# A change to a kernel

A Trainium2 kernel in Tile. Each change is traced through the code before it is run; then its result is given, and at the end why.

## The inputs

From the reference program:

~~~python
D_MODEL = 1024
BATCH = 1
SEQ = 512
DEPTH = 2
CHUNK = 64
Q_BLOCK = 128
N_MEM = 256
N_A_LAYERS = DEPTH // 2
N_B_LAYERS = DEPTH - N_A_LAYERS
EPS = 1e-6
M_HEADS = 4
M_HEAD_DIM = D_MODEL // M_HEADS
M_WIDTH = M_HEADS * M_HEAD_DIM
CONV_W = 4
B_HEADS = 8
QK_NOPE = 128
QK_ROPE = 64
QK_HEAD = QK_NOPE + QK_ROPE
V_HEAD = 128
B_WIDTH = B_HEADS * V_HEAD
Q_LORA = 384
KV_LORA = 256
ROPE_THETA = 10000.0
MEM_HEADS = 4
MEM_HEAD_DIM = 128
MEM_WIDTH = MEM_HEADS * MEM_HEAD_DIM
A_IN = 2 * M_WIDTH + 3 * M_WIDTH + 2 * M_HEADS + 2 * MEM_WIDTH
B_IN = Q_LORA + B_WIDTH + 2 * MEM_WIDTH
A_MIX = M_WIDTH + MEM_WIDTH
B_MIX = B_WIDTH + MEM_WIDTH
kernel_name = "yoco_mlstm_mla_memory_trunk"
~~~

The reference program's inputs, by name, type and shape:

~~~text
x: float32 [1, 512, 1024]
mem: float32 [1, 256, 1024]
positions: int32 [1, 512]
a_norm: float32 [1, 1024]
a_w_in: float32 [1, 1024, 6152]
a_conv_w: float32 [1, 4, 2048]
a_conv_b: float32 [1, 2048]
a_ig_bias: float32 [1, 4]
a_fg_bias: float32 [1, 4]
a_h_norm: float32 [1, 1024]
a_w_out: float32 [1, 1536, 1024]
b_norm: float32 [1, 1024]
b_w_in: float32 [1, 1024, 2432]
b_q_lat_norm: float32 [1, 384]
b_w_q_up: float32 [1, 384, 1536]
b_q_gain: float32 [1, 192]
b_w_out: float32 [1, 1536, 1024]
kv_norm: float32 [1024]
w_kv_a: float32 [1024, 320]
kv_lat_norm: float32 [256]
w_kv_b: float32 [256, 2048]
k_gain: float32 [192]
mem_norm: float32 [1024]
mem_w_kv: float32 [2, 1024, 1024]
mem_q_gain: float32 [2, 128]
mem_k_gain: float32 [2, 128]
~~~

## The kernel

This version passes the check below. Parts that the changes do not touch are left out, as marked.

~~~python
from contextlib import ExitStack
import concourse.bass as bass
import concourse.tile as tile
from concourse import mybir
from concourse._compat import with_exitstack
from concourse.masks import make_identity
F32 = mybir.dt.float32
F32R = mybir.dt.float32r
I32 = mybir.dt.int32
BF16 = mybir.dt.bfloat16
AF = mybir.ActivationFunctionType
ALU = mybir.AluOpType
AX = mybir.AxisListType
P = 128
S = 512
NT = 4
D = 1024
KT = 8
NM = 256
EPS = 1e-6
_PV = {}
_n = 0
for _name, _w in (("an", 8), ("bn", 8), ("kvn", 8), ("mn", 8), ("cw", 64), ("cb", 16), ("hn", 8),
                  ("qlg", 3), ("kvlg", 2), ("mqg", 2), ("mkg", 2), ("qgn", 1), ("kgn", 1), ("gb", 1),
                  ("qgr", 64), ("kgr", 64), ("inv", 32)):
    _PV[_name] = _n
    _n += _w
NPV = _n
NS2 = 7
ROUND = 1.5 * 2.0 ** 23
TURN = (5.112087819725275e-08, 3.2437010161333668e-12, -2.4743378162384033e-05, -1.0299422801979132e-09)
TWO_PI = (6.283203125, -1.7881393432617188e-05, 6.357301909411278e-08)
PI = 3.1415925
def weave(main, side, n=1):
    for _ in main:
        for _ in range(n):
            next(side, None)
    for _ in side:
        pass
def chain(*gens):
    for g in gens:
        yield from g
def drain(g):
    for _ in g:
        pass
@with_exitstack
def trunk(ctx: ExitStack, tc: tile.TileContext, pv_d, pos_d, x_d, memT_d, wmem_d, wg_d, wa_d, woa_d,
          wkva_d, wql_d, wb_d, wkvb_d, wqup_d, wob_d, out_d):
    nc = tc.nc
    V, A, G, PE = nc.vector, nc.scalar, nc.gpsimd, nc.tensor
    cp = ctx.enter_context(tc.tile_pool(name="cp", bufs=1))
    wp = ctx.enter_context(tc.tile_pool(name="wp", bufs=1))
    sp = ctx.enter_context(tc.tile_pool(name="sp", bufs=1))
    dp = ctx.enter_context(tc.tile_pool(name="dp", bufs=1, space=bass.MemoryType.DRAM))
    pp = ctx.enter_context(tc.tile_pool(name="pp", bufs=1, space=bass.MemoryType.PSUM))
    cnt = [0]
    def nm(s):
        cnt[0] += 1
        return f"{s}_{cnt[0]}"
    def st(shape, tag, bufs=1, dt=F32):
        return sp.tile(shape, dt, tag=tag, bufs=bufs, name=nm(tag))
    def tiny(shape, dt=F32):
        return sp.tile(shape, dt, tag="tiny", bufs=40, name=nm("tiny"))
    def s2(shape=(P, 512)):
        return st(list(shape), "s2", NS2)
    def acc(shape=(P, 512)):
        return pp.tile(list(shape), F32, tag="acc", bufs=4, name=nm("acc"))
    def att(shape=(P, 512)):
        return pp.tile(list(shape), F32, tag="att", bufs=2, name=nm("att"))
    def tps(shape=(P, 512)):
        return pp.tile(list(shape), F32, tag="tp", bufs=2, name=nm("tp"))
    pv = cp.tile([P, NPV], F32, name="pv")
    pos = cp.tile([P, NT], I32, name="pos")
    ident = cp.tile([P, P], F32, name="ident")
    mhalf = cp.tile([P, 16], F32, name="mhalf")
    one = cp.tile([P, 1], F32, name="one")
# ... lines 77 to 79 left out
    warm = cp.tile([P, 1], F32, name="warm")
    A.activation(warm, one, AF.Exp)
    def col(name, i=0):
        o = _PV[name] + i
        return pv[:, o:o + 1]
    def split(hi, lo, src, scale=None):
        if scale is None:
            A.activation(hi, src, AF.Copy)
            V.tensor_tensor(out=lo, in0=src, in1=hi.bitcast(F32), op=ALU.subtract)
        else:
            A.activation(hi, src, AF.Identity, scale=scale)
            V.scalar_tensor_tensor(out=lo, in0=src, scalar=scale, in1=hi.bitcast(F32),
                                   op0=ALU.mult, op1=ALU.subtract)
    def load(src, nk, ncol, gain=None, pieces=1):
        n = nk * ncol
        raw = wp.tile([P, 1024], F32, tag="wr", bufs=2, name=nm("wr"))
        hi = wp.tile([P, 1024], F32R, tag="wh", bufs=2, name=nm("wh"))
        lo = wp.tile([P, 1024], F32R, tag="wl", bufs=2, name=nm("wl"))
        nc.sync.dma_start(raw[:, :n], src)
        r3 = raw[:, :n].rearrange("p (k c) -> p k c", k=nk)
        if gain is not None:
            G.tensor_tensor(out=r3, in0=r3, in1=gain.unsqueeze(2).broadcast_to([P, nk, ncol]), op=ALU.mult)
        for i in range(pieces):
            ps_ = slice(i * n // pieces, (i + 1) * n // pieces)
            split(hi[:, ps_], lo[:, ps_], raw[:, ps_])
        return (hi[:, :n].rearrange("p (k c) -> p k c", k=nk), lo[:, :n].rearrange("p (k c) -> p k c", k=nk))
    def prod(items, start, stop):
        left = {}
        for it in items:
            left[id(it[0])] = left.get(id(it[0]), 0) + 1
        seen = set()
        for ps, a_, w_, lhs in items:
            for x in a_:
                PE.matmul(ps, x if lhs else w_[0], w_[0] if lhs else x,
                          start=start and id(ps) not in seen, stop=False)
                seen.add(id(ps))
        for ps, a_, w_, lhs in items:
            left[id(ps)] -= 1
            PE.matmul(ps, a_[0] if lhs else w_[1], w_[1] if lhs else a_[0], start=False,
                      stop=stop and left[id(ps)] == 0)
    def prod_tok(pss, act, w, nk, k0, first, last, done=None):
        n = len(pss)
        step = 1 if last else 2
        for t0 in range(0, n, step):
# ... lines 124 to 127 left out
            if step == 2 or t0 % 2 == 1:
                yield
    def sub(pair, *idx):
        return (pair[0][idx], pair[1][idx])
    def rpow(out, ss, mul, add, n):
        t = tiny([P, n])
        G.tensor_scalar(t, ss, mul, add, op0=ALU.mult, op1=ALU.add)
        G.tensor_tensor(out=out, in0=t, in1=mhalf[:, :n], op=ALU.pow)
    def sqsum(src, accum, scale=1.0):
        j = st([P, 512], "junk", 1, BF16)
        A.activation(j[:, :src.shape[-1]], src, AF.Square, scale=scale, accum_out=accum)
    def proj_T(w, hT, ps):
        for k in range(0, KT, 4):
            prod([(ps, sub(hT, slice(None), j), sub(w, slice(None), j), False) for j in range(k, k + 4)],
                 k == 0, k == 4)
            yield
    def rows(hT, k, t):
        return sub(hT, slice(None), k, slice(t * P, (t + 1) * P))
    def silu2(out, src, t=None):
        t = s2() if t is None else t
        A.activation(t, src, AF.Tanh, scale=0.5)
        V.scalar_tensor_tensor(out=out, in0=t, scalar=1.0, in1=src, op0=ALU.add, op1=ALU.mult)
    rs_mem = cp.tile([P, 2], F32, name="rs_mem")
    gg = cp.tile([P, 3], F32, name="gg")
# ... lines 152 to 170 left out
        def tok(k, t):
            i = (slice(None), k % 4, slice(t * P, (t + 1) * P))
            return his[k // 4][i], los[k // 4][i]
# ... lines 174 to 182 left out
    def mem_kv(l, mT, mkT, mv, preload=None):
        for half in range(2):
# ... lines 185 to 188 left out
            if half == 0:
# ... lines 190 to 199 left out
                for t in range(2):
                    for h in range(4):
                        hs = slice(h * P, (h + 1) * P)
                        V.tensor_scalar(mks[t][:, hs], mks[t][:, hs], r[:, t, h:h + 1], None, op0=ALU.mult)
            else:
                for t in range(2):
                    A.activation(mv[:, t], pss[t], AF.Identity, scale=rs_mem[:, t:t + 1])
                for t in range(2):
                    tp = tps([P, 4, P])
                    for h in range(4):
                        PE.transpose(tp[:, h], mks[t][:, h * P:(h + 1) * P], ident)
                    A.activation(mkT[:, :, t * P:(t + 1) * P], tp, AF.Identity, scale=gg[:, l:l + 1])
    def mem_proj(w_d, hT, gain, tag, mu):
        mq = [st([P, 2, S], tag[0], tag[1]) for _ in range(4)]
        sz = mq[1::2]
        mq = mq[0::2]
        rq = st([P, NT, 4], "rq", 1)
        ss = tiny([P, NT, 4])
        mu.extend((mq, sz, rq))
        pss = [acc() for _ in range(NT)]
        for c in range(4):
            w = load(w_d[c], 2, 512, None if gain is None else pv[:, _PV[gain] + 2 * c:_PV[gain] + 2 * c + 2])
            yield from prod_tok(pss, lambda k, t: rows(hT, k, t), w, 2, 2 * c, c == 0, c == 3)
        qs = []
        for t in range(NT):
            q = s2()
            qs.append(q)
            A.activation(q, pss[t], AF.Copy)
            for h in range(4):
                sqsum(q[:, h * P:(h + 1) * P], ss[:, t, h:h + 1])
        rpow(rq.rearrange("p a b -> p (a b)"), ss.rearrange("p a b -> p (a b)"), 1.0, P * EPS, 16)
        for c in range(4):
            w = load(w_d[4 + c], KT, P, None if gain is None else pv[:, _PV[gain]:_PV[gain] + KT])
            ps = acc()
            yield from proj_T(w, hT, ps)
            silu2(sz[c // 2][:, c % 2], ps)
            tp = tps([P, 4, P])
            for h in range(4):
                PE.transpose(tp[:, h], qs[c][:, h * P:(h + 1) * P], ident)
            for j in range(2):
                V.tensor_copy(mq[j][:, :, c * P:(c + 1) * P], tp[:, 2 * j:2 * j + 2])
            yield
    def softmax_rows(ps, n, rq, ncol):
        mx = tiny([P, n])
        V.tensor_reduce(mx, ps, axis=AX.X, op=ALU.max)
        nb = tiny([P, n])
        V.scalar_tensor_tensor(out=nb, in0=mx, scalar=-1.0, in1=rq, op0=ALU.mult, op1=ALU.mult)
        pr = s2([P, 512])
        p3 = pr[:, :n * ncol].rearrange("p (a b) -> p a b", a=n)
        sm = tiny([P, n])
        for j in range(n):
            A.activation(p3[:, j], ps[:, j], AF.Exp, bias=nb[:, j:j + 1], scale=rq[:, j:j + 1],
                         accum_out=sm[:, j:j + 1])
        V.reciprocal(sm, sm)
        for j in range(n):
            V.tensor_scalar(p3[:, j], p3[:, j], sm[:, j:j + 1], None, op0=ALU.mult)
        return p3
    def gate_out(yT, row, ps, sz):
        y = s2()
        V.scalar_tensor_tensor(out=y, in0=ps, scalar=0.5, in1=sz, op0=ALU.mult, op1=ALU.mult)
        split(yT[0][:, row], yT[1][:, row], y)
    def mem_attn(mu, mkT, mv, yT):
        mq, sz, rq = mu
        prs, pTs = {}, {}
        def scores(h):
            prs[h] = []
            for j in range(2):
                ps = att([P, 2, 256])
                for t in range(2):
                    tt = 2 * j + t
                    PE.matmul(ps[:, t], mq[h // 2][:, h % 2, tt * P:(tt + 1) * P], mkT[:, h], start=True, stop=True)
                prs[h].append(softmax_rows(ps, 2, rq[:, 2 * j:2 * j + 2, h], 256))
        def trans(h):
            pT = st([P, 2, S], "s4", 2)
            for kt in range(2):
                tp = tps()
                for t in range(NT):
                    PE.transpose(tp[:, t * P:(t + 1) * P], prs[h][t // 2][:, t % 2, kt * P:(kt + 1) * P], ident)
                if kt == 0:
                    A.activation(pT[:, kt], tp, AF.Copy)
                else:
                    V.tensor_copy(pT[:, kt], tp)
            pTs[h] = pT
        def values(h):
            ps = att()
            for kt in range(2):
                PE.matmul(ps, mv[:, kt, h * P:(h + 1) * P], pTs[h][:, kt], start=kt == 0, stop=kt == 1)
            gate_out(yT, 8 + h, ps, sz[h // 2][:, h % 2])
        for i in range(6):
            if 0 <= i - 1 < 4:
                trans(i - 1)
            if i < 4:
                scores(i)
            if 0 <= i - 2 < 4:
                values(i - 2)
            yield
    def load_x(src, eng):
        xs = []
        for half in range(2):
            ts = []
            for j in range(2):
                t_ = st([P, 2, 512], "u4", 5)
                eng.dma_start(t_, src[j * 256:(j + 1) * 256, half * 512:(half + 1) * 512]
                              .rearrange("(t p) c -> p t c", p=P))
                ts += [t_[:, 0], t_[:, 1]]
            xs.append(ts)
        return xs
    def out_proj(w_d, yT, done):
        for half in range(2):
            pss = [acc() for _ in range(NT)]
            for c in range(6):
                w = load(w_d[half * 6 + c], 2, 512)
                yield from prod_tok(pss, lambda k, t: rows(yT, (8, 9, 10, 11, 0, 1, 2, 3, 4, 5, 6, 7)[k], t), w, 2, 2 * c,
                                    c == 0, c == 5, lambda t, ps: done(half, t, ps))
    A.dma_start(pv, pv_d)
    A.dma_start(pos, pos_d)
    tabs = cp.tile([P, 4, NT, 64], F32, name="tabs")
    def rope_tables():
# ... lines 318 to 325 left out
        def rnd(out, src, mag=1.0):
            V.tensor_scalar(out, src, ROUND * mag, ROUND * mag, op0=ALU.add, op1=ALU.subtract)
        def tt(out, x, y, op):
            V.tensor_tensor(out=out, in0=x, in1=y, op=op)
        def fma(out, x, c, y):
            V.scalar_tensor_tensor(out=out, in0=x, scalar=c, in1=y, op0=ALU.mult, op1=ALU.add)
# ... lines 332 to 335 left out
        V.tensor_scalar(t1, a0, TURN[0], None, op0=ALU.mult)
# ... lines 337 to 339 left out
        V.tensor_scalar(t1, a1, TURN[2], None, op0=ALU.mult)
# ... lines 341 to 346 left out
        def reduce():
            V.tensor_scalar(t1, r, 0.15915494309189535, None, op0=ALU.mult)
            rnd(t1, t1)
            for c in TWO_PI:
                fma(r, t1, -c, r)
# ... lines 352 to 360 left out
        cs = t2.rearrange("p (a b) -> p a b", a=NT)
        for i, gname in enumerate(("qgr", "kgr")):
            o = _PV[gname]
            g1 = pv[:, o:o + 32].unsqueeze(1).broadcast_to([P, NT, 32])
            g2 = pv[:, o + 32:o + 64].unsqueeze(1).broadcast_to([P, NT, 32])
            tt(tabs[:, 2 * i, :, 0:32], cs, g1, ALU.mult)
            tt(tabs[:, 2 * i, :, 32:64], cs, g2, ALU.mult)
            V.tensor_scalar(a1, t1, -1.0, None, op0=ALU.mult)
            tt(tabs[:, 2 * i + 1, :, 0:32], a1.rearrange("p (a b) -> p a b", a=NT), g2, ALU.mult)
            tt(tabs[:, 2 * i + 1, :, 32:64], sn, g1, ALU.mult)
    def new_mkv():
        return st([P, 4, NM], "mkT"), st([P, 2, 512], "mv")
    V.tensor_tensor(out=gg[:, 0:2], in0=pv[:, _PV["mqg"]:_PV["mqg"] + 2],
                    in1=pv[:, _PV["mkg"]:_PV["mkg"] + 2], op=ALU.mult)
    V.tensor_tensor(out=gg[:, 2:3], in0=col("qgn"), in1=col("kgn"), op=ALU.mult)
    pre = {}
    def early(q):
        if q < 2:
            pre[q] = load(wmem_d[0, q], 2, 512, pieces=2)
    mT, mnorm = load_memT(True, early)
    mkT, mv = new_mkv()
    hT = (st([P, KT, S], "hTh", 1, F32R), st([P, KT, S], "hTl", 1, F32R))
    yT = (st([P, 12, S], "yTh", 1, F32R), st([P, 12, S], "yTl", 1, F32R))
    def x_prep(xs, hT):
        rs = tiny([P, NT])
        sa = tiny([P, 2, NT])
# ... lines 387 to 394 left out
        V.tensor_tensor(out=sa[:, 0], in0=sa[:, 0], in1=sa[:, 1], op=ALU.add)
# ... lines 396 to 410 left out
    for _ in range(3):
        next(kv0)
    mnorm()
    next(xp)
    weave(kv0, xp)
    bcol = cp.tile([P, NT, 4, 4], F32, name="bcol")
    em = cp.tile([P, NT, 4], F32, name="em")
    m4 = st([P, S], "m4")
    def gates():
        w = load(wg_d, KT, 36)
        ps = acc([36, S])
        prod([(ps, sub(hT, slice(None), k), sub(w, slice(None), k), False) for k in range(KT)], True, True)
        gw = st([36, 2, S], "s4", 2)
        fr = gw[32:36, 0]
        e = gw[32:36, 1]
        A.activation(fr, ps[32:36], AF.Identity, bias=pv[32:36, _PV["gb"]:_PV["gb"] + 1])
        A.activation(e, fr, AF.Abs)
        A.activation(e, e, AF.Exp, scale=-1.0)
        A.activation(e, e, AF.Ln, bias=one[32:36])
        lf = s2([4, S])
        V.scalar_tensor_tensor(out=lf, in0=fr, scalar=0.0, in1=e, op0=ALU.min, op1=ALU.subtract)
# ... lines 432 to 437 left out
        V.tensor_tensor_scan(b, mask, lf, 0.0, op0=ALU.mult, op1=ALU.add)
        R = s2([P, S])
        V.memset(R, 0.0)
        V.tensor_tensor(out=R[0:4], in0=ir, in1=b, op=ALU.subtract)
        b3 = b.rearrange("p (a b) -> p a b", a=NT)
        T = tiny([4, 3, 4])
        V.tensor_copy(T[:, 0], b3[:, :, P - 1])
        V.tensor_tensor(out=T[:, 1, 0:3], in0=T[:, 0, 0:3], in1=T[:, 0, 1:4], op=ALU.add)
        V.tensor_tensor(out=T[:, 2, 0:2], in0=T[:, 1, 0:2], in1=T[:, 0, 2:4], op=ALU.add)
# ... lines 447 to 456 left out
        V.scalar_tensor_tensor(out=lf, in0=b, scalar=-1.0, in1=ir, op0=ALU.mult, op1=ALU.subtract)
        V.tensor_scalar(lf, lf, 85.0, None, op0=ALU.min)
        tp = tps([P, NT, P])
# ... lines 460 to 463 left out
        tp = tps([P, NT, 4])
# ... lines 465 to 469 left out
    def a_qk(h):
        i0 = 8 + 20 * (h // 2) + 12 * (h % 2)
        for name in "qk":
            heads[h][name] = st([P, 2, S], "qk", 4)
        for i in range(4):
            w = load(wa_d[i0 + i], KT, P)
            ps = acc()
            yield from proj_T(w, hT, ps)
            j = (8 if i >= 2 else 0) + 2 * h + i % 2
            raw = s2()
            A.activation(raw, ps, AF.Copy)
            u = s2()
            V.tensor_scalar(u, raw, col("cw", 48 + j), col("cb", j), op0=ALU.mult, op1=ALU.add)
            for d in range(1, 4):
                V.scalar_tensor_tensor(out=u[:, d:], in0=raw[:, :S - d], scalar=col("cw", (3 - d) * 16 + j),
                                       in1=u[:, d:], op0=ALU.mult, op1=ALU.add)
            silu2(heads[h]["qk"[i // 2]][:, i % 2], u, raw)
            yield
    def tok_proj(i0, evac):
        pss = [acc() for _ in range(NT)]
        for c in range(4):
            w = load(wa_d[i0 + c], 2, 512)
            yield from prod_tok(pss, lambda k, t: rows(hT, k, t), w, 2, 2 * c, c == 0, c == 3, evac)
    def a_v(pr):
        vs = []
        for j in range(2):
            v = st([P, NT, 258], "v", 2)
            G.memset(v[:, :, 256:258], 1.0)
            heads[2 * pr + j]["v"] = v
            vs.append(v)
        def evac(t, ps):
            for j in range(2):
                A.activation(vs[j][:, t, 0:256], ps[:, j * 256:(j + 1) * 256], AF.Copy)
        return tok_proj(12 + 20 * pr, evac)
    def a_oz(h):
        gt = st([P, NT, 256], ("gt", "z4")[h % 2])
        heads[h]["g"] = gt
        def evac(t, ps):
            th = s2()
            A.activation(th, ps, AF.Tanh, scale=0.5)
            V.scalar_tensor_tensor(out=th[:, 256:], in0=th[:, 256:], scalar=1.0, in1=ps[:, 256:],
                                   op0=ALU.add, op1=ALU.mult)
            V.scalar_tensor_tensor(out=gt[:, t], in0=th[:, :256], scalar=1.0, in1=th[:, 256:],
                                   op0=ALU.add, op1=ALU.mult)
        return tok_proj(8 + 20 * (h // 2) + (8, 16)[h % 2], evac)
    OFF = (0, 512, 896, 1152)
    def blk(c, i):
        o = OFF[c] + (i - c) * P
        return slice(o, o + P)
    def a_attn(h):
        q, k, v, gt = (heads[h][n] for n in "qkvg")
        mb = s2()
        G.partition_broadcast(mb, m4[32 * h:32 * h + 1, :])
        e = st([P, 1280], "e", 1)
        for c in range(NT):
            dg = e[:, blk(c, c)]
            G.tensor_scalar(dg, mb[:, c * P:(c + 1) * P], -1.0, bcol[:, c, 0, h:h + 1], op0=ALU.mult, op1=ALU.add)
            G.affine_select(dg, dg, pattern=[[1, P]], compare_op=ALU.is_ge, fill=-1.0e5, base=0,
                            channel_multiplier=-1)
            A.activation(dg, dg, AF.Exp)
            for i in range(c + 1, NT):
                A.activation(e[:, blk(c, i)], mb[:, i * P:(i + 1) * P], AF.Exp, bias=bcol[:, c, i - c, h:h + 1],
                             scale=-1.0)
        for c in range(NT):
            n = (NT - c) * P
            ps = att()
            for d in range(2):
                PE.matmul(ps[:, :n], k[:, d, c * P:(c + 1) * P], q[:, d, c * P:], start=d == 0, stop=d == 1)
            es = e[:, OFF[c]:OFF[c] + n]
            V.scalar_tensor_tensor(out=es, in0=ps[:, :n], scalar=1.0 / 64.0, in1=es, op0=ALU.mult, op1=ALU.mult)
            if c == 1:
                yield
        yield
        num = st([P, NT, 258], "s4", 2)
        ss = tiny([P, NT])
        for i in range(NT):
            ps = att()
            for c in range(i + 1):
                PE.matmul(ps[:, :258], e[:, blk(c, i)], v[:, c], start=c == 0, stop=c == i)
            A.activation(num[:, i], ps[:, :258], AF.Copy)
            sqsum(num[:, i, 0:256], ss[:, i:i + 1])
            if i == 1:
                yield
        den = tiny([P, NT])
        V.scalar_tensor_tensor(out=den, in0=num[:, :, 256], scalar=-1.0, in1=num[:, :, 256], op0=ALU.mult, op1=ALU.max)
        V.tensor_tensor(out=den, in0=den, in1=em[:, :, h], op=ALU.max)
        V.reciprocal(den, den)
        V.tensor_tensor(out=ss, in0=ss, in1=den, op=ALU.mult)
        V.tensor_tensor(out=ss, in0=ss, in1=den, op=ALU.mult)
        r = tiny([P, NT])
        rpow(r, ss, 1.0 / 256, EPS, NT)
        V.scalar_tensor_tensor(out=r, in0=den, scalar=0.25, in1=r, op0=ALU.mult, op1=ALU.mult)
        for i in range(NT):
            V.scalar_tensor_tensor(out=num[:, i, 0:256], in0=num[:, i, 0:256], scalar=r[:, i:i + 1], in1=gt[:, i],
                                   op0=ALU.mult, op1=ALU.mult)
        yield
        yield
        for d in range(2):
            tp = tps()
            for i in range(NT):
                PE.transpose(tp[:, i * P:(i + 1) * P], num[:, i, d * P:(d + 1) * P], ident)
            row = 2 * h + d
            split(yT[0][:, row], yT[1][:, row], tp, col("hn", row))
        yield
    mu = []
    drain(mem_proj(wa_d, hT, None, ("u4", 5), mu))
    weave(chain(a_qk(0), a_v(0), a_oz(0)), mem_attn(mu, mkT, mv, yT))
    rope_tables()
    weave(chain(a_qk(1), a_oz(1)), a_attn(0))
    weave(chain(a_qk(2), a_v(1), a_oz(2)), a_attn(1))
    weave(chain(a_qk(3), a_oz(3)), a_attn(2))
    x1 = []
    x1_d = dp.tile([S, D], F32, name="x1_d")
    ss1 = cp.tile([P, NT, 2], F32, name="ss1")
    def a_done(half, t, ps):
        V.tensor_tensor(out=x1[half][t], in0=ps, in1=x1[half][t], op=ALU.add)
        sqsum(x1[half][t], ss1[:, t, half:half + 1])
        nc.sync.dma_start(x1_d[t * P:(t + 1) * P, half * 512:(half + 1) * 512], x1[half][t])
    x1.extend(load_x(x_d, nc.sync))
    op = out_proj(woa_d, yT, a_done)
    at = a_attn(3)
    for _ in range(12):
        next(op)
        next(at, None)
    drain(at)
    mT, _ = load_memT(False)
    drain(op)
    mkT, mv = new_mkv()
    kv1 = mem_kv(1, mT, mkT, mv)
    hT = (st([P, KT, S], "hTh", 1, F32R), st([P, KT, S], "hTl", 1, F32R))
    yT = (st([P, 12, S], "yTh", 1, F32R), st([P, 12, S], "yTl", 1, F32R))
    def b_prep():
        for t in range(NT):
            s1 = tiny([P, 1])
            V.tensor_tensor(out=s1, in0=ss1[:, t, 0:1], in1=ss1[:, t, 1:2], op=ALU.add)
            rs = tiny([P, 1])
            rpow(rs, s1, 1.0 / D, EPS, 1)
            for half in range(2):
                xn = s2()
                V.tensor_scalar(xn, x1[half][t], rs, None, op0=ALU.mult)
                tp = tps([P, 4, P])
                for k in range(4):
                    PE.transpose(tp[:, k], xn[:, k * P:(k + 1) * P], ident)
                split(hT[0][:, half * 4:half * 4 + 4, t * P:(t + 1) * P],
                      hT[1][:, half * 4:half * 4 + 4, t * P:(t + 1) * P], tp)
            yield
    weave(kv1, b_prep())
    sspe = cp.tile([P, NT], F32, name="sspe")
    ckT = tuple([t_[:, k] for k in range(2)] for t_ in [st([P, 2, S], "u4", 5, F32R) for _ in range(2)])
    ql = [st([P, 2, S], "u4", 5, F32R) for _ in range(3)]
    qlT = ([ql[0][:, 0], ql[0][:, 1], ql[1][:, 0]], [ql[2][:, 0], ql[2][:, 1], ql[1][:, 1]])
    class Latent:
        def __init__(self, w_d, ncol, gain, n, dstT, gname):
            self.w_d, self.ncol, self.gain, self.n, self.dstT, self.gname = w_d, ncol, gain, n, dstT, gname
        def mm(self):
            self.pss = [acc() for _ in range(NT)]
            for c in range(4):
                w = load(self.w_d[c], 2, self.ncol, pv[:, _PV[self.gain] + 2 * c:_PV[self.gain] + 2 * c + 2])
                yield from prod_tok([ps[:, :self.ncol] for ps in self.pss], lambda k, t: rows(hT, k, t), w, 2, 2 * c,
                                    c == 0, c == 3)
        def evac(self):
            ss = tiny([P, NT])
            self.cs = []
            for t in range(NT):
                c_ = s2()
                self.cs.append(c_)
                A.activation(c_[:, :self.ncol], self.pss[t][:, :self.ncol], AF.Copy)
                sqsum(c_[:, :self.n], ss[:, t:t + 1])
                if self.ncol > self.n:
                    sqsum(c_[:, self.n:self.ncol], sspe[:, t:t + 1])
            r = tiny([P, NT])
            rpow(r, ss, 1.0 / self.n, EPS, NT)
            for t in range(NT):
                c_ = self.cs[t][:, :self.n]
                V.tensor_scalar(c_, c_, r[:, t:t + 1], None, op0=ALU.mult)
        def trans(self):
            for k in range(self.n // P):
                tp = tps()
                for t in range(NT):
                    PE.transpose(tp[:, t * P:(t + 1) * P], self.cs[t][:, k * P:(k + 1) * P], ident)
                split(self.dstT[0][k], self.dstT[1][k], tp, col(self.gname, k))
    lk = Latent(wkva_d, 320, "kvn", 256, ckT, "kvlg")
    lq = Latent(wql_d, 384, "bn", 384, qlT, "qlg")
    def rope(out, src, ti, tmp, tab):
        G.tensor_tensor(out=out, in0=src, in1=tab(2 * ti, 0, 64), op=ALU.mult)
        G.tensor_tensor(out=tmp[..., 0:32], in0=src[..., 32:64], in1=tab(2 * ti + 1, 0, 32), op=ALU.mult)
        G.tensor_tensor(out=tmp[..., 32:64], in0=src[..., 0:32], in1=tab(2 * ti + 1, 32, 64), op=ALU.mult)
        G.tensor_tensor(out=out, in0=out, in1=tmp, op=ALU.add)
    kb = st([P, NT, 64], "m4")
    drain(lk.mm())
    lk.evac()
    for t in range(NT):
        rope(kb[:, t], lk.cs[t][:, 256:320], 1, st([P, 64], "qt", 2), lambda i, a, b, t=t: tabs[:, i, t, a:b])
    drain(lq.mm())
    lk.trans()
    lq.evac()
    mu = []
    mp = mem_proj(wb_d, hT, "bn", ("qk", 4), mu)
    for _ in range(4):
        next(mp)
    lq.trans()
    drain(mp)
    pairs = {}
    def lat(c, k, t):
        return c[0][k][:, t * P:(t + 1) * P], c[1][k][:, t * P:(t + 1) * P]
    def b_z(p, c):
        sz = pairs[p]["z"]
        w = load(wb_d[8 + 2 * p + c], KT, P, pv[:, _PV["bn"]:_PV["bn"] + KT])
        ps = acc()
        yield from proj_T(w, hT, ps)
        silu2(sz[:, c], ps)
        yield
    def b_kv(p):
        d = pairs.setdefault(p, {})
        kns = st([P, NT, 256], "s4", 2)
        krs = s2([P, NT, P])
        d["v"] = vt = st([P, NT, 256], ("gt", "mkT")[p % 2])
        d["rr"] = st([P, 2, S], "v", 2)
        d["z"] = st([P, 2, S], ("z4", "mv")[p % 2])
        d["ks"] = kns, krs
        w = load(wkvb_d[p], 2, 512)
        for t in range(NT):
            ps = acc()
            prod([(ps, lat(ckT, k, t), sub(w, slice(None), k), True) for k in range(2)], True, True)
            V.tensor_copy(kns[:, t], ps[:, 0:256])
            A.activation(vt[:, t], ps[:, 256:512], AF.Copy)
            ss = tiny([P, 2])
            for h in range(2):
                sqsum(kns[:, t, h * P:(h + 1) * P], ss[:, h:h + 1])
            V.tensor_scalar(ss, ss, sspe[:, t:t + 1], None, op0=ALU.add)
            r2 = tiny([P, 2])
            rpow(r2, ss, 1.0 / 192, EPS, 2)
            for h in range(2):
                hs = slice(h * P, (h + 1) * P)
                V.tensor_scalar(kns[:, t, hs], kns[:, t, hs], r2[:, h:h + 1], None, op0=ALU.mult)
                G.tensor_scalar(krs[:, t, h * 64:(h + 1) * 64], kb[:, t], r2[:, h:h + 1], None, op0=ALU.mult)
            yield
    def b_kvT(p):
        d = pairs[p]
        kns, krs = d["ks"]
        d["kn"] = kn = st([P, 2, S], "qk", 4)
        for h in range(2):
            tp = tps()
            for t in range(NT):
                PE.transpose(tp[:, t * P:(t + 1) * P], kns[:, t, h * P:(h + 1) * P], ident)
            A.activation(kn[:, h], tp, AF.Identity, scale=gg[:, 2:3])
        tp = tps()
        for t in range(NT):
            PE.transpose(tp[:, t * P:(t + 1) * P], krs[:, t], ident)
        V.tensor_copy(d["rr"][:, 0], tp)
    def b_q(p):
        d = pairs[p]
        d["rq"] = rqp = st([P, NT, 2], "rqp", 2)
        w = load(wqup_d[p][:, 0:768], 2, 384), load(wqup_d[p][:, 768:1152], 1, 384)
        qns = st([P, NT, 256], "s4", 2)
        qrs = s2([P, NT, P])
        d["qs"] = qns, qrs
        ssq = tiny([P, NT, 2])
        for t in range(NT):
            ps = acc([P, 384])
            prod([(ps, lat(qlT, k, t), sub(w[k // 2], slice(None), k % 2), True) for k in range(3)], True, True)
            p3 = ps.rearrange("p (a b) -> p a b", a=2)
            V.tensor_copy(qns[:, t].rearrange("p (a b) -> p a b", a=2), p3[:, :, 0:P])
            qx = st([P, 2, 64], "qx", 2)
            A.activation(qx, p3[:, :, P:192], AF.Copy)
            for h in range(2):
                sqsum(p3[:, h], ssq[:, t, h:h + 1])
            rope(qrs[:, t].rearrange("p (a b) -> p a b", a=2), qx, 0, st([P, 2, 64], "qt", 2),
                 lambda i, a, b, t=t: tabs[:, i, t, a:b].unsqueeze(1).broadcast_to([P, 2, b - a]))
            yield
        rpow(rqp.rearrange("p a b -> p (a b)"), ssq.rearrange("p a b -> p (a b)"), 1.0, 192 * EPS, 8)
    def b_qT(p):
        d = pairs[p]
        qns, qrs = d["qs"]
        d["qn"] = qn = st([P, 2, S], "qk", 4)
        for h in range(2):
            tp = tps()
            for t in range(NT):
                PE.transpose(tp[:, t * P:(t + 1) * P], qns[:, t, h * P:(h + 1) * P], ident)
            V.tensor_copy(qn[:, h], tp)
        tp = tps()
        for t in range(NT):
            PE.transpose(tp[:, t * P:(t + 1) * P], qrs[:, t], ident)
        V.tensor_copy(d["rr"][:, 1], tp)
    def b_attn(p):
        kn, qn, rr, vt, sz, rqp = (pairs[p][n] for n in ("kn", "qn", "rr", "v", "z", "rq"))
        prs, pTs = {}, {}
        def scores(h, i):
            hr = slice(h * 64, (h + 1) * 64)
            n = (i + 1) * P
            qs = slice(i * P, (i + 1) * P)
            ps = att()
            PE.matmul(ps[:, :n], qn[:, h, qs], kn[:, h, :n], start=True, stop=False)
            PE.matmul(ps[:, :n], rr[hr, 1, qs], rr[hr, 0, :n], start=False, stop=True)
            V.memset(ps[0:64, n - 64:n], -1.0e30)
            prs[h, i] = softmax_rows(ps[:, :n].rearrange("p (a b) -> p a b", a=1), 1, rqp[:, i, h:h + 1], n)
        def trans(h, i):
            if i == 0:
                pTs[h] = st([P, 1280], "e", 1)
            tp = tps([P, NT, P])
            for c in range(i + 1):
                PE.transpose(tp[:, c], prs[h, i][:, 0, c * P:(c + 1) * P], ident)
            o = i * (i + 1) // 2
            dst = pTs[h].rearrange("p (a b) -> p a b", b=P)[:, o:o + i + 1]
            if i % 2:
                A.activation(dst, tp[:, :i + 1], AF.Copy)
            else:
                V.tensor_copy(dst, tp[:, :i + 1])
        def values(h):
            ps = att()
            for i in range(NT):
                for c in range(i + 1):
                    o = (i * (i + 1) // 2 + c) * P
                    PE.matmul(ps[:, i * P:(i + 1) * P], vt[:, c, h * P:(h + 1) * P], pTs[h][:, o:o + P],
                              start=c == 0, stop=c == i)
            gate_out(yT, 2 * p + h, ps, sz[:, h])
        units = [(h, i) for h in range(2) for i in (3, 2, 1, 0)]
        units = [(h, i) for h in range(2) for i in range(NT)]
        lag = 2
        for n in range(len(units) + lag + 1):
            if n < len(units):
                scores(*units[n])
            if 0 <= n - lag < len(units):
                trans(*units[n - lag])
            m = n - lag - 1
            if m >= 0 and m % 4 == 3:
                values(m // 4)
            yield
    def b_pair(p):
        yield from b_kv(p)
        z = b_z(p, 0)
        yield next(z)
        b_kvT(p)
        yield from z
        yield from b_q(p)
        z = b_z(p, 1)
        yield next(z)
        b_qT(p)
        yield from z
    weave(b_pair(0), mem_attn(mu, mkT, mv, yT))
    for p in range(1, 4):
        weave(b_pair(p), b_attn(p - 1))
    x1 = load_x(x1_d, nc.sync)
    def b_done(half, t, ps):
        o = s2()
        V.tensor_tensor(out=o, in0=ps, in1=x1[half][t], op=ALU.add)
        A.dma_start(out_d[t * P:(t + 1) * P, half * 512:(half + 1) * 512], o)
    weave(out_proj(wob_d, yT, b_done), b_attn(3), 2)
_OUTS = [((1, S, D), 'float32')]
def _pack(i):
    import numpy as np
    def c(a):
        return np.ascontiguousarray(a)
    def cols(v):
        v = np.asarray(v, dtype=np.float32).reshape(-1, P)
        return v.T
    def chunk(w, k0, nk, c0, nc_):
        b = w[k0 * P:(k0 + nk) * P, c0:c0 + nc_].reshape(nk, P, nc_)
        return b.transpose(1, 0, 2).reshape(P, nk * nc_)
# ... lines 829 to 834 left out
    def rep(v):
        return np.broadcast_to(v, (P, v.shape[0]))
# ... lines 837 to 845 left out
    r["x"] = c(f["x"][0])
    r["memT"] = c(f["mem"][0].T.reshape(KT, P, NM).transpose(1, 0, 2))
    r["wmem"] = c(np.stack([np.stack([chunk(f["mem_w_kv"][l], 2 * k, 2, half * 512, 512)
                                      for half in range(2) for k in range(4)]) for l in range(2)]))
    wa = f["a_w_in"][0]
    gp = np.zeros((D, 36), np.float32)
    gp[:, 0:4] = wa[:, 5120:5124]
    gp[:, 32:36] = wa[:, 5124:5128]
    r["wg"] = c(chunk(gp, 0, KT, 0, 36))
    ch = [chunk(wa, 2 * k, 2, 5128, 512) for k in range(4)]
    ch += [chunk(wa, 0, KT, 5640 + t * P, P) for t in range(4)]
    def qk(h):
        return [chunk(wa, 0, KT, base + h * 256 + t * P, P) for base in (0, 1024) for t in range(2)]
    def oz(h):
        w = np.concatenate([wa[:, 3072 + h * 256:3328 + h * 256], wa[:, 4096 + h * 256:4352 + h * 256]], axis=1)
        return [chunk(w, 2 * k, 2, 0, 512) for k in range(4)]
    for pr in range(2):
        ch += qk(2 * pr)
# ... lines 864 to 866 left out
    def wout(w):
        return c(np.stack([chunk(w, (8, 10, 0, 2, 4, 6)[cc], 2, half * 512, 512)
                           for half in range(2) for cc in range(6)]))
# ... lines 870 to 884 left out
def kernel(**inputs):
# ... lines 886 to 893 left out
    for name in ("pv", "pos", "x", "memT", "wmem", "wg", "wa", "woa", "wkva", "wql", "wb", "wkvb", "wqup",
# ... lines 895 to 897 left out
        args.append(nc.dram_tensor(f"in_{name}_dram", a.shape, _mybir.dt.from_np(a.dtype), kind="ExternalInput").ap())
    args.append(nc.dram_tensor("out_0_dram", (S, D), _mybir.dt.from_np(_np.dtype("float32")),
# ... lines 900 to 905 left out
~~~

## The check

Each version is built for the chip and then run in the instruction-level simulator with its race detector on. The run must end, and the outputs must be finite and agree with the reference within bounds. A version can fail by a data race, a semaphore race, a deadlock, NaN or inf, wrong values, a read of memory that it has not written, or a refusal by the build. The simulator fills memory that was never written with NaN and refuses most reads of bytes that still belong to an earlier tile. Tile gives a tile its slot at its first write; tiles of one tag take their slots in the order in which the code first writes them, while other ready work may be reordered; a deadlock over slots is found when the kernel is built.

## Change 1, to the kernel above

~~~diff
--- before.py
+++ after.py
@@ -26,7 +26,7 @@
     _PV[_name] = _n
     _n += _w
 NPV = _n
-NS2 = 7
+NS2 = 6
 ROUND = 1.5 * 2.0 ** 23
 TURN = (5.112087819725275e-08, 3.2437010161333668e-12, -2.4743378162384033e-05, -1.0299422801979132e-09)
 TWO_PI = (6.283203125, -1.7881393432617188e-05, 6.357301909411278e-08)
@@ -203,16 +203,16 @@
                         V.tensor_scalar(mks[t][:, hs], mks[t][:, hs], r[:, t, h:h + 1], None, op0=ALU.mult)
             else:
                 for t in range(2):
-                    A.activation(mv[:, t], pss[t], AF.Identity, scale=rs_mem[:, t:t + 1])
+                    split(mv[0][:, t], mv[1][:, t], pss[t], rs_mem[:, t:t + 1])
                 for t in range(2):
                     tp = tps([P, 4, P])
                     for h in range(4):
                         PE.transpose(tp[:, h], mks[t][:, h * P:(h + 1) * P], ident)
-                    A.activation(mkT[:, :, t * P:(t + 1) * P], tp, AF.Identity, scale=gg[:, l:l + 1])
+                    ts_ = slice(t * P, (t + 1) * P)
+                    split(mkT[0][:, :, ts_], mkT[1][:, :, ts_], tp, gg[:, l:l + 1])
     def mem_proj(w_d, hT, gain, tag, mu):
-        mq = [st([P, 2, S], tag[0], tag[1]) for _ in range(4)]
-        sz = mq[1::2]
-        mq = mq[0::2]
+        mq = [(st([P, 2, S], *tag[0], F32R), st([P, 2, S], *tag[1], F32R)) for _ in range(2)]
+        sz = [st([P, 2, S], *tag[0]) for _ in range(2)]
         rq = st([P, NT, 4], "rq", 1)
         ss = tiny([P, NT, 4])
         mu.extend((mq, sz, rq))
@@ -237,7 +237,7 @@
             for h in range(4):
                 PE.transpose(tp[:, h], qs[c][:, h * P:(h + 1) * P], ident)
             for j in range(2):
-                V.tensor_copy(mq[j][:, :, c * P:(c + 1) * P], tp[:, 2 * j:2 * j + 2])
+                split(mq[j][0][:, :, c * P:(c + 1) * P], mq[j][1][:, :, c * P:(c + 1) * P], tp[:, 2 * j:2 * j + 2])
             yield
     def softmax_rows(ps, n, rq, ncol):
         mx = tiny([P, n])
@@ -267,23 +267,21 @@
                 ps = att([P, 2, 256])
                 for t in range(2):
                     tt = 2 * j + t
-                    PE.matmul(ps[:, t], mq[h // 2][:, h % 2, tt * P:(tt + 1) * P], mkT[:, h], start=True, stop=True)
+                    prod([(ps[:, t], sub(mq[h // 2], slice(None), h % 2, slice(tt * P, (tt + 1) * P)),
+                           sub(mkT, slice(None), h), True)], True, True)
                 prs[h].append(softmax_rows(ps, 2, rq[:, 2 * j:2 * j + 2, h], 256))
         def trans(h):
-            pT = st([P, 2, S], "s4", 2)
+            pT = st([P, 2, S], "s4", 2, F32R), st([P, 2, S], ("gt", "z4")[h % 2], 1, F32R)
             for kt in range(2):
                 tp = tps()
                 for t in range(NT):
                     PE.transpose(tp[:, t * P:(t + 1) * P], prs[h][t // 2][:, t % 2, kt * P:(kt + 1) * P], ident)
-                if kt == 0:
-                    A.activation(pT[:, kt], tp, AF.Copy)
-                else:
-                    V.tensor_copy(pT[:, kt], tp)
+                split(pT[0][:, kt], pT[1][:, kt], tp)
             pTs[h] = pT
         def values(h):
             ps = att()
-            for kt in range(2):
-                PE.matmul(ps, mv[:, kt, h * P:(h + 1) * P], pTs[h][:, kt], start=kt == 0, stop=kt == 1)
+            prod([(ps, sub(pTs[h], slice(None), kt), sub(mv, slice(None), kt, slice(h * P, (h + 1) * P)), False)
+                  for kt in range(2)], True, True)
             gate_out(yT, 8 + h, ps, sz[h // 2][:, h % 2])
         for i in range(6):
             if 0 <= i - 1 < 4:
@@ -369,7 +367,8 @@
             tt(tabs[:, 2 * i + 1, :, 0:32], a1.rearrange("p (a b) -> p a b", a=NT), g2, ALU.mult)
             tt(tabs[:, 2 * i + 1, :, 32:64], sn, g1, ALU.mult)
     def new_mkv():
-        return st([P, 4, NM], "mkT"), st([P, 2, 512], "mv")
+        return ((st([P, 4, NM], "mkT", 1, F32R), st([P, 4, NM], "v", 2, F32R)),
+                (st([P, 2, 512], "mv", 1, F32R), st([P, 2, 512], "v", 2, F32R)))
     V.tensor_tensor(out=gg[:, 0:2], in0=pv[:, _PV["mqg"]:_PV["mqg"] + 2],
                     in1=pv[:, _PV["mkg"]:_PV["mkg"] + 2], op=ALU.mult)
     V.tensor_tensor(out=gg[:, 2:3], in0=col("qgn"), in1=col("kgn"), op=ALU.mult)
@@ -417,9 +416,17 @@
     em = cp.tile([P, NT, 4], F32, name="em")
     m4 = st([P, S], "m4")
     def gates():
-        w = load(wg_d, KT, 36)
-        ps = acc([36, S])
-        prod([(ps, sub(hT, slice(None), k), sub(w, slice(None), k), False) for k in range(KT)], True, True)
+        w = load(wg_d, KT, 8)
+        pg = acc([P, NT, 8])
+        gtk = st([P, NT, 36], "qk", 4)
+        G.memset(gtk, 0.0)
+        for t in range(NT):
+            prod([(pg[:, t], rows(hT, k, t), sub(w, slice(None), k), True) for k in range(KT)], True, True)
+        V.tensor_copy(gtk[:, :, 0:4], pg[:, :, 0:4])
+        V.tensor_copy(gtk[:, :, 32:36], pg[:, :, 4:8])
+        ps = tps([36, S])
+        for t in range(NT):
+            PE.transpose(ps[:, t * P:(t + 1) * P], gtk[:, t], ident)
         gw = st([36, 2, S], "s4", 2)
         fr = gw[32:36, 0]
         e = gw[32:36, 1]
@@ -493,14 +500,14 @@
     def a_v(pr):
         vs = []
         for j in range(2):
-            v = st([P, NT, 258], "v", 2)
-            G.memset(v[:, :, 256:258], 1.0)
+            v = st([P, NT, 258], "v", 2, F32R), st([P, NT, 256], "u4", 5, F32R)
+            G.memset(v[0][:, :, 256:258].bitcast(F32), 1.0)
             heads[2 * pr + j]["v"] = v
             vs.append(v)
         def evac(t, ps):
             for j in range(2):
-                A.activation(vs[j][:, t, 0:256], ps[:, j * 256:(j + 1) * 256], AF.Copy)
-        return tok_proj(12 + 20 * pr, evac)
+                split(vs[j][0][:, t, 0:256], vs[j][1][:, t], ps[:, j * 256:(j + 1) * 256])
+        yield from tok_proj(12 + 20 * pr, evac)
     def a_oz(h):
         gt = st([P, NT, 256], ("gt", "z4")[h % 2])
         heads[h]["g"] = gt
@@ -511,7 +518,7 @@
                                    op0=ALU.add, op1=ALU.mult)
             V.scalar_tensor_tensor(out=gt[:, t], in0=th[:, :256], scalar=1.0, in1=th[:, 256:],
                                    op0=ALU.add, op1=ALU.mult)
-        return tok_proj(8 + 20 * (h // 2) + (8, 16)[h % 2], evac)
+        yield from tok_proj(8 + 20 * (h // 2) + (8, 16)[h % 2], evac)
     OFF = (0, 512, 896, 1152)
     def blk(c, i):
         o = OFF[c] + (i - c) * P
@@ -520,23 +527,28 @@
         q, k, v, gt = (heads[h][n] for n in "qkvg")
         mb = s2()
         G.partition_broadcast(mb, m4[32 * h:32 * h + 1, :])
-        e = st([P, 1280], "e", 1)
-        for c in range(NT):
-            dg = e[:, blk(c, c)]
-            G.tensor_scalar(dg, mb[:, c * P:(c + 1) * P], -1.0, bcol[:, c, 0, h:h + 1], op0=ALU.mult, op1=ALU.add)
-            G.affine_select(dg, dg, pattern=[[1, P]], compare_op=ALU.is_ge, fill=-1.0e5, base=0,
-                            channel_multiplier=-1)
-            A.activation(dg, dg, AF.Exp)
-            for i in range(c + 1, NT):
-                A.activation(e[:, blk(c, i)], mb[:, i * P:(i + 1) * P], AF.Exp, bias=bcol[:, c, i - c, h:h + 1],
-                             scale=-1.0)
+        ph = st([P, 1280], "e", 1, F32R)
+        pl = st([P, 896], "u4", 5, F32R), st([P, 384], "u4", 5, F32R)
+        def low(c, i):
+            o = blk(c, i).start - (0 if c < 2 else 896)
+            return pl[c // 2][:, o:o + P]
         for c in range(NT):
             n = (NT - c) * P
+            e = s2()
+            G.tensor_scalar(e[:, :P], mb[:, c * P:(c + 1) * P], -1.0, bcol[:, c, 0, h:h + 1], op0=ALU.mult, op1=ALU.add)
+            G.affine_select(e[:, :P], e[:, :P], pattern=[[1, P]], compare_op=ALU.is_ge, fill=-1.0e5, base=0,
+                            channel_multiplier=-1)
+            A.activation(e[:, :P], e[:, :P], AF.Exp)
+            for i in range(c + 1, NT):
+                A.activation(e[:, (i - c) * P:(i - c + 1) * P], mb[:, i * P:(i + 1) * P], AF.Exp,
+                             bias=bcol[:, c, i - c, h:h + 1], scale=-1.0)
             ps = att()
             for d in range(2):
                 PE.matmul(ps[:, :n], k[:, d, c * P:(c + 1) * P], q[:, d, c * P:], start=d == 0, stop=d == 1)
-            es = e[:, OFF[c]:OFF[c] + n]
-            V.scalar_tensor_tensor(out=es, in0=ps[:, :n], scalar=1.0 / 64.0, in1=es, op0=ALU.mult, op1=ALU.mult)
+            V.scalar_tensor_tensor(out=e[:, :n], in0=ps[:, :n], scalar=1.0 / 64.0, in1=e[:, :n], op0=ALU.mult,
+                                   op1=ALU.mult)
+            o = OFF[c] - (0 if c < 2 else 896)
+            split(ph[:, OFF[c]:OFF[c] + n], pl[c // 2][:, o:o + n], e[:, :n])
             if c == 1:
                 yield
         yield
@@ -545,7 +557,9 @@
         for i in range(NT):
             ps = att()
             for c in range(i + 1):
-                PE.matmul(ps[:, :258], e[:, blk(c, i)], v[:, c], start=c == 0, stop=c == i)
+                PE.matmul(ps[:, :258], ph[:, blk(c, i)], v[0][:, c], start=c == 0, stop=False)
+                PE.matmul(ps[:, :258], low(c, i), v[0][:, c], start=False, stop=False)
+                PE.matmul(ps[:, :256], ph[:, blk(c, i)], v[1][:, c], start=False, stop=c == i)
             A.activation(num[:, i], ps[:, :258], AF.Copy)
             sqsum(num[:, i, 0:256], ss[:, i:i + 1])
             if i == 1:
@@ -572,7 +586,7 @@
             split(yT[0][:, row], yT[1][:, row], tp, col("hn", row))
         yield
     mu = []
-    drain(mem_proj(wa_d, hT, None, ("u4", 5), mu))
+    drain(mem_proj(wa_d, hT, None, (("u4", 5), ("qk", 4)), mu))
     weave(chain(a_qk(0), a_v(0), a_oz(0)), mem_attn(mu, mkT, mv, yT))
     rope_tables()
     weave(chain(a_qk(1), a_oz(1)), a_attn(0))
@@ -615,9 +629,12 @@
             yield
     weave(kv1, b_prep())
     sspe = cp.tile([P, NT], F32, name="sspe")
-    ckT = tuple([t_[:, k] for k in range(2)] for t_ in [st([P, 2, S], "u4", 5, F32R) for _ in range(2)])
-    ql = [st([P, 2, S], "u4", 5, F32R) for _ in range(3)]
-    qlT = ([ql[0][:, 0], ql[0][:, 1], ql[1][:, 0]], [ql[2][:, 0], ql[2][:, 1], ql[1][:, 1]])
+    ckT, qlT = [], []
+    def new_lat(n):
+        ts = [st([P, 2, S], "u4", 5, F32R) for _ in range(n)]
+        if n == 2:
+            return [[t_[:, k] for k in range(2)] for t_ in ts]
+        return [[ts[0][:, 0], ts[0][:, 1], ts[1][:, 0]], [ts[2][:, 0], ts[2][:, 1], ts[1][:, 1]]]
     class Latent:
         def __init__(self, w_d, ncol, gain, n, dstT, gname):
             self.w_d, self.ncol, self.gain, self.n, self.dstT, self.gname = w_d, ncol, gain, n, dstT, gname
@@ -643,6 +660,7 @@
                 c_ = self.cs[t][:, :self.n]
                 V.tensor_scalar(c_, c_, r[:, t:t + 1], None, op0=ALU.mult)
         def trans(self):
+            self.dstT.extend(new_lat(self.n // P))
             for k in range(self.n // P):
                 tp = tps()
                 for t in range(NT):
@@ -656,19 +674,22 @@
         G.tensor_tensor(out=tmp[..., 32:64], in0=src[..., 0:32], in1=tab(2 * ti + 1, 32, 64), op=ALU.mult)
         G.tensor_tensor(out=out, in0=out, in1=tmp, op=ALU.add)
     kb = st([P, NT, 64], "m4")
-    drain(lk.mm())
-    lk.evac()
-    for t in range(NT):
-        rope(kb[:, t], lk.cs[t][:, 256:320], 1, st([P, 64], "qt", 2), lambda i, a, b, t=t: tabs[:, i, t, a:b])
-    drain(lq.mm())
-    lk.trans()
-    lq.evac()
+    kl = cp.tile([P, 2, S], F32R, name="kl")
+    G.memset(kl[64:128, 0].bitcast(F32), 0.0)
+    G.memset(kl[0:64, 1].bitcast(F32), 0.0)
+    def latents():
+        yield from lk.mm()
+        lk.evac()
+        for t in range(NT):
+            rope(kb[:, t], lk.cs[t][:, 256:320], 1, st([P, 64], "qt", 2), lambda i, a, b, t=t: tabs[:, i, t, a:b])
+        yield from lq.mm()
+        lk.trans()
+        lq.evac()
+        yield
+        lq.trans()
     mu = []
-    mp = mem_proj(wb_d, hT, "bn", ("qk", 4), mu)
-    for _ in range(4):
-        next(mp)
-    lq.trans()
-    drain(mp)
+    drain(mem_proj(wb_d, hT, "bn", (("qk", 4), ("u4", 5)), mu))
+    weave(latents(), mem_attn(mu, mkT, mv, yT))
     pairs = {}
     def lat(c, k, t):
         return c[0][k][:, t * P:(t + 1) * P], c[1][k][:, t * P:(t + 1) * P]
@@ -684,7 +705,6 @@
         kns = st([P, NT, 256], "s4", 2)
         krs = s2([P, NT, P])
         d["v"] = vt = st([P, NT, 256], ("gt", "mkT")[p % 2])
-        d["rr"] = st([P, 2, S], "v", 2)
         d["z"] = st([P, 2, S], ("z4", "mv")[p % 2])
         d["ks"] = kns, krs
         w = load(wkvb_d[p], 2, 512)
@@ -707,16 +727,21 @@
     def b_kvT(p):
         d = pairs[p]
         kns, krs = d["ks"]
-        d["kn"] = kn = st([P, 2, S], "qk", 4)
+        d["kn"] = kn = st([P, 2, S], "qk", 4, F32R), st([P, 2, S], "qk", 4, F32R)
+        d["kh"] = kh = st([P, 2, S], "v", 2, F32R)
         for h in range(2):
             tp = tps()
             for t in range(NT):
                 PE.transpose(tp[:, t * P:(t + 1) * P], kns[:, t, h * P:(h + 1) * P], ident)
-            A.activation(kn[:, h], tp, AF.Identity, scale=gg[:, 2:3])
+            split(kn[0][:, h], kn[1][:, h], tp, gg[:, 2:3])
         tp = tps()
         for t in range(NT):
             PE.transpose(tp[:, t * P:(t + 1) * P], krs[:, t], ident)
-        V.tensor_copy(d["rr"][:, 0], tp)
+        for h in range(2):
+            hs = slice(h * 64, (h + 1) * 64)
+            A.activation(kh[hs, h], tp[hs], AF.Copy)
+            V.tensor_copy(kh[64 - h * 64:128 - h * 64, h], tp[hs])
+            V.tensor_tensor(out=kl[hs, h], in0=tp[hs], in1=kh[hs, h].bitcast(F32), op=ALU.subtract)
     def b_q(p):
         d = pairs[p]
         d["rq"] = rqp = st([P, NT, 2], "rqp", 2)
@@ -741,26 +766,32 @@
     def b_qT(p):
         d = pairs[p]
         qns, qrs = d["qs"]
-        d["qn"] = qn = st([P, 2, S], "qk", 4)
+        d["qn"] = qn = st([P, 2, S], "qk", 4, F32R), st([P, 2, S], "qk", 4, F32R)
+        d["qr"] = qr = st([P, 2, S], "v", 2, F32R)
         for h in range(2):
             tp = tps()
             for t in range(NT):
                 PE.transpose(tp[:, t * P:(t + 1) * P], qns[:, t, h * P:(h + 1) * P], ident)
-            V.tensor_copy(qn[:, h], tp)
+            split(qn[0][:, h], qn[1][:, h], tp)
         tp = tps()
         for t in range(NT):
             PE.transpose(tp[:, t * P:(t + 1) * P], qrs[:, t], ident)
-        V.tensor_copy(d["rr"][:, 1], tp)
+        for h in range(2):
+            hs = slice(h * 64, (h + 1) * 64)
+            A.activation(qr[hs, h], tp[hs], AF.Copy)
+            V.tensor_tensor(out=qr[64 - h * 64:128 - h * 64, h], in0=tp[hs], in1=qr[hs, h].bitcast(F32),
+                            op=ALU.subtract)
     def b_attn(p):
-        kn, qn, rr, vt, sz, rqp = (pairs[p][n] for n in ("kn", "qn", "rr", "v", "z", "rq"))
+        kn, qn, kh, qr, vt, sz, rqp = (pairs[p][n] for n in ("kn", "qn", "kh", "qr", "v", "z", "rq"))
         prs, pTs = {}, {}
         def scores(h, i):
-            hr = slice(h * 64, (h + 1) * 64)
             n = (i + 1) * P
+            m = max(n, 256)
             qs = slice(i * P, (i + 1) * P)
             ps = att()
-            PE.matmul(ps[:, :n], qn[:, h, qs], kn[:, h, :n], start=True, stop=False)
-            PE.matmul(ps[:, :n], rr[hr, 1, qs], rr[hr, 0, :n], start=False, stop=True)
+            prod([(ps[:, :m], sub(qn, slice(None), h, qs), sub(kn, slice(None), h, slice(0, m)), True)], True, False)
+            PE.matmul(ps[:, :m], qr[:, h, qs], kh[:, h, :m], start=False, stop=False)
+            PE.matmul(ps[:, :m], qr[:, h, qs], kl[:, h, :m], start=False, stop=True)
             V.memset(ps[0:64, n - 64:n], -1.0e30)
             prs[h, i] = softmax_rows(ps[:, :n].rearrange("p (a b) -> p a b", a=1), 1, rqp[:, i, h:h + 1], n)
         def trans(h, i):
@@ -797,16 +828,14 @@
             yield
     def b_pair(p):
         yield from b_kv(p)
-        z = b_z(p, 0)
-        yield next(z)
-        b_kvT(p)
-        yield from z
+        yield from b_z(p, 0)
         yield from b_q(p)
         z = b_z(p, 1)
         yield next(z)
+        b_kvT(p)
         b_qT(p)
         yield from z
-    weave(b_pair(0), mem_attn(mu, mkT, mv, yT))
+    drain(b_pair(0))
     for p in range(1, 4):
         weave(b_pair(p), b_attn(p - 1))
     x1 = load_x(x1_d, nc.sync)
@@ -848,10 +877,7 @@
     r["wmem"] = c(np.stack([np.stack([chunk(f["mem_w_kv"][l], 2 * k, 2, half * 512, 512)
                                       for half in range(2) for k in range(4)]) for l in range(2)]))
     wa = f["a_w_in"][0]
-    gp = np.zeros((D, 36), np.float32)
-    gp[:, 0:4] = wa[:, 5120:5124]
-    gp[:, 32:36] = wa[:, 5124:5128]
-    r["wg"] = c(chunk(gp, 0, KT, 0, 36))
+    r["wg"] = c(chunk(wa, 0, KT, 5120, 8))
     ch = [chunk(wa, 2 * k, 2, 5128, 512) for k in range(4)]
     ch += [chunk(wa, 0, KT, 5640 + t * P, P) for t in range(4)]
     def qk(h):
~~~

### Trace

1. The hunks, in order.
- `NS2 = 6`: tag "s2" loses one slot.
- `mem_kv`: `mv` and `mkT` become hi/lo pairs written by `split`.
- `mem_proj`: `mq` becomes two hi/lo pairs on two tags, and `sz` two tiles on the first tag. The copy of `tp` becomes a `split`.
- `mem_attn`: matmuls go through `prod`; the low half of `pT` takes "gt"/"z4".
- `new_mkv`: low halves take the two "v" slots.
- `gates`: a token-major projection into `pg` [P, NT, 8], then `gtk` ("qk"), then transposes into a `tps` tile.
- `a_v`, `a_oz`: lazy generators; `v` gets a low half in "u4".
- `a_attn`: `e` becomes "s2" pieces; `ph` in "e", `pl` in two "u4" tiles, three matmuls per block.
- Latents: `new_lat` allocates late; `latents()` is woven with `mem_attn`; a new constant tile `kl`.
- `b_kvT`, `b_qT`, `b_attn`: pairs `kn`, `qn` (four "qk"), `kh`, `qr` (two "v"); `b_pair` is reordered.
- `_pack`: `wg` becomes columns 5120 to 5127.

2. "s2" with six slots. `b_pair` before `b_kvT` yields 4 (`b_kv`) + 3 (`b_z`) + 4 (`b_q`) + 1 = 12 times, and `b_attn` has 8 + 2 + 1 = 11 trips. At trip 7, which falls after the first `b_q` token, live tiles are `krs`, `qrs` and probabilities 5, 6, 7: five. At trip 6 they are `krs`, two probabilities after `trans`, and `y`: four. `mem_proj` holds four `qs` plus the Tanh scratch: five. The layer-B latent tiles `lk.cs` number four; could `mem_attn` need three more beside them? `lk.mm` yields eight times before `lk.evac`, and `mem_attn` has six trips, so it has ended. The scratch of `gates` and `x_prep` is partly left out, so their sums cannot be formed.

3. "v" and "u4" in layer A. `mkT[1]` and `mv[1]` hold both "v" slots until `mem_attn` ends. `a_qk(0)` yields 4 × 3 = 12 times, so the six trips end before `a_v(0)` writes `G.memset(v[0][:, :, 256:258].bitcast(F32), 1.0)`. The lazy `yield from tok_proj` is what puts that allocation late. "u4" holds `mq` hi 2 and `sz` 2, freed by then; later two low values plus `pl` 2 make four of five. `a_v(1)` follows the 12 yields of `a_qk(2)`, by which time the six yields of `a_attn(1)` are over. No cycle here.

4. "qk", "gt", "z4" and "s4". Layer A: `mq` lo 2 plus `a_qk(0)`'s 2 make four. Layer B: `mq` hi 2 and `sz` 2 make four, freed with `mem_attn`. For pair p the four tiles `kn`, `qn` are written first after 12 trips offered to `b_attn(p - 1)`, which needs 11, so its last `scores` precedes them in code. `kns` and `qns` both live until `b_kvT`/`b_qT`: exactly two "s4" slots. `trans(2)` on trip 3 reuses "gt" after `values(0)` on trip 2. The latent tiles need 2 + 3 = 5 "u4" slots, after `mq` lo has ended. These counts close.

5. `a_attn` indexing. `OFF = (0, 512, 896, 1152)`; `pl[0]` has 896 columns for c = 0, 1 and `pl[1]` 384 for c = 2, 3. For c = 2, `OFF[2] - 896` = 0, n = 256; for c = 3, 1152 - 896 = 256, n = 128, ending at 384. `low(3, 3)` reads 256 to 384. Columns 256 and 257 of `ps` receive `ph` and `low` times ones. Does the absent `stop` on those two columns matter? The Trainium skill's PSUM page says `last_mm` has no observable effect, so the data are right.

6. Rope operands. `qr[:, h]` holds hi at partitions `hs` and lo at the other 64; `kh[:, h]` holds hi in both halves; `kl[:, h]` holds lo at `hs` and zero elsewhere by the two `G.memset` lines, `kl[64:128, 0]` and `kl[0:64, 1]`. Then `qr`·`kh` gives qhi·khi + qlo·khi, and `qr`·`kl` gives qhi·klo. Every byte is written before `scores` reads. With m = 256 for i = 0 the extra columns 128 to 255 of `kn` and `kh` are written too, and only `:n` is read out.

7. `prod` in its new callers. It identifies an accumulation by Python object: `start=start and id(ps) not in seen`, then `seen.add(id(ps))`. `proj_T` passes one `ps` name for all k, and so do `b_kv` and `values`. `mem_attn` scores passes `ps[:, t]` and `b_attn` passes `ps[:, :m]`, each in a one-item list, so one start each: right.

8. `gates`: `prod([(pg[:, t], rows(hT, k, t), sub(w, slice(None), k), True) for k in range(KT)], True, True)`. The expression `pg[:, t]` is evaluated inside the comprehension, once for each k. Could the eight items share an id? Each slicing builds an access pattern, and the list keeps all eight alive, so no id is reused; a shared id would need the slicing to return a cached object, which nothing printed does. So `seen` misses for every k.

9. By hand for t = 0. k = 0: hi of `hT` times `w[0]` with start=True, then lo with start=False. k = 1: id is new, so start=True again on the same eight columns. By the Trainium skill's PSUM page, such a matmul clears the bits of the bank and overwrites its output. The k = 0 sum is lost. The same at k = 2 to 7. After the first loop `pg[:, 0]` holds only the k = 7 product. The second loop, all start=False, adds hi times `w[1]` for all eight k, which are only rounding remainders.

10. Does a later line restore the other seven tiles? `V.tensor_copy(gtk[:, :, 0:4], pg[:, :, 0:4])` and the copy to 32:36 read `pg` as it stands. The zeroed `gtk` is transposed to 36 rows, and `fr` is read from `ps[32:36]`. The contraction thus covers 128 of D = 1024 inputs. The values are finite: bits and data of `pg` were written by those matmuls. Starts for t = 1 to 3 clear bits, not data, so data of t = 0 stay.

11. The `_pack` hunk agrees with the new layout: columns 0:4 are 5120:5124 and 4:8 are 5124:5128, `load(wg_d, KT, 8)` takes 64 columns. The gates then feed `bcol`, `em` and `m4`, which weight every block of `a_attn`. Both input and forget gates are wrong for all four heads, and the layer's output goes through `x1` into everything after.

12. Forecast. Slots and ownership close as counted, apart from the unseen scratch. The restart in `gates` is certain on every schedule, so disagreement with the reference is expected. Remaining doubt: whether the gate biases dominate enough to stay in bounds.

Verdict before the run: it gives wrong values (chance of passing: 8 in 100).

### Result

The version deadlocked.

~~~text
DeadlockException: Deadlock detected!
Tile u4_564_3201 (needed by I-3217, InstTensorTensor from kernel.py::88) is waiting for a slot of tag 'u4' of pool 'sp' (bufs=5); all of that tag's slots are held by u4_439_2444, u4_551_3168, u4_552_3170, u4_553_3172, u4_554_3174.
Tile att_583_3318 (needed by I-3319, InstMatmult from kernel.py::560) is waiting for a slot of tag 'att' of pool 'pp' (bufs=2); all of that tag's slots are held by att_579_3289, att_581_3296.
Tile wh_624_3575 (needed by I-3578, InstActivation from kernel.py::87) is waiting for a slot of tag 'wh' of pool 'wp' (bufs=2); all of that tag's slots are held by wh_602_3467, wh_621_3545.
Tile acc_616_3540 (needed by I-3550, InstMatmult from kernel.py::113) is waiting for a slot of tag 'acc' of pool 'pp' (bufs=4); all of that tag's slots are held by acc_555_3176, acc_556_3177, acc_557_3178, acc_558_3179.
Tile wr_629_3634 (needed by I-3637, InstDMACopy from kernel.py::98) is waiting for a slot of tag 'wr' of pool 'wp' (bufs=2); all of that tag's slots are held by wr_623_3574, wr_626_3604.
If the tiles on a line above must be live at the same time, raise bufs= for their tag or give some of them another tag.
  line 927, in kernel: with _tile.TileContext(nc, schedule_with_timeline_sim=True) as tc:
~~~

## Trying a fix

The deadlock's root is line 1: u4_564 is `pl[0]` of `a_attn(3)`, wanted by the low write in `split`. Its five holders are u4_439, the low `v` of head 3, and u4_551 to u4_554, the four tiles of `load_x`. Those four live until `b_prep`, after `drain(at)`, so 1 + 4 + 2 = 7 exceeds 5. att_583 (line 2) needs matmuls that read `pl`; the acc, wh and wr lines are the stalled output projection behind it. The change's `pl` line set this off; step 3 left `load_x` out. A repair must take both `pl` tiles of head 3 off "u4". "qk" has two slots free once head 2 is scored, each wide enough for 896. The deadlock hid steps 8 and 9: in `gates` each `pg[:, t]` is a fresh object for `prod`. One view per `t` mends it.

~~~diff
--- before.py
+++ after.py
@@ -422,5 +422,6 @@
         G.memset(gtk, 0.0)
         for t in range(NT):
-            prod([(pg[:, t], rows(hT, k, t), sub(w, slice(None), k), True) for k in range(KT)], True, True)
+            pgt = pg[:, t]
+            prod([(pgt, rows(hT, k, t), sub(w, slice(None), k), True) for k in range(KT)], True, True)
         V.tensor_copy(gtk[:, :, 0:4], pg[:, :, 0:4])
         V.tensor_copy(gtk[:, :, 32:36], pg[:, :, 4:8])
@@ -529,5 +530,6 @@
         G.partition_broadcast(mb, m4[32 * h:32 * h + 1, :])
         ph = st([P, 1280], "e", 1, F32R)
-        pl = st([P, 896], "u4", 5, F32R), st([P, 384], "u4", 5, F32R)
+        pt = ("qk", 4) if h == 3 else ("u4", 5)
+        pl = st([P, 896], *pt, F32R), st([P, 384], *pt, F32R)
         def low(c, i):
             o = blk(c, i).start - (0 if c < 2 else 896)
~~~

In `a_attn(3)` "u4" now holds 1 + 4 = 5 and "qk" holds q, k and two `pl` tiles, four of four. Both are free before `mem_proj` of layer B writes them. No tag grows, so no space is added. With one view per `t`, `prod` starts each gate sum once. Left-out lines of `load_memT` and `mem_kv` could still want a slot, and a numeric fault may yet show; passing looks likelier than not. Chance of passing: 80 in 100.

The patched version passed the check.

The run passed, which bears out the count of seven tiles for five slots. The patch cures the deadlock for the check and keeps the change's low halves; the patched version was not run on a chip. It gives up the two "qk" slots that stood spare during head 3, so `pl` there waits for head 2's q and k. The try's "A repair must take both `pl` tiles of head 3 off "u4"" is too strong: by the message's own advice, two more "u4" slots, where space allows, or another tag for any two of the seven tiles would also make the count fit. No run tested the `gates` hunk alone, so that fault stays likely, not shown.

## Why change 1 failed

A slot is freed only by its tile's last use. So when all slots of a tag are held and a further tile is wanted, at least one holder must be able to reach its last use without work that waits for that further tile. The x tiles wait for `a_done`, whose sums end with `yT` rows 6 and 7, and only `a_attn(3)` writes those. Before the change `a_attn` used no "u4" and `v` had no low half, so x held four of five slots.

The second rule is from `prod`: in a call with `start` true a sum starts once per Python object, so all items of one sum in that call must share one view.

On a chip. The build stops while the instructions are being ordered, so no program exists and nothing reaches a chip.

The trace in hindsight. Step 3 went wrong: "later two low values plus `pl` 2 make four of five" and "No cycle here." It never visited `x1.extend(load_x(x_d, nc.sync))`, which stands before the loop that advances `a_attn(3)`. Step 12 repeated the error with "Slots and ownership close as counted".

Steps 8 and 9 named a second fault. The failing version's values were never run, since the build stopped first, and the patched version makes one view per `t`, so that fault is likely but unshown. Ranking it first was wrong: a deadlock at build precedes any value.

To carry over. When a change puts new tiles on an existing tag, list every allocation of that tag in code order, prefetch loads included, and check that, where the slots are all held, at least one earlier holder can be released by work that does not need the new tile.
